# A change to a kernel

A Trainium2 kernel in Tile. Each change is traced through the code before it is run; then its result is given, and at the end why.

## The inputs

From the reference program:

~~~python
D_MODEL = 1024
BATCH = 1
SEQ = 256
DEPTH = 2
H_A = 8
D_A = 64
H_I = 4
D_I = 64
TOPK_MAX = 256
H_B = 4
D_B = 64
D_FF = 2816
CONV_W = 3
PLE_DIM = 256
ROPE_THETA = 10000.0
Q_BLOCK = 128
EPS = 1e-6
W_A = H_A * D_A
W_B = H_B * 2 * D_B
N_IN = W_A + D_A + D_A + H_I * D_I + D_I + H_I + 2 * (H_B * 2 * D_B) + W_B + 2 * D_MODEL
kernel_name = 'hybrid_dsa_diffattn_convffn_ple'
_drawn_inputs = setup_inputs
def setup_inputs(seed: int = 0) -> dict:
    key = jax.random.key(seed)
    ks = jax.random.split(key, 24)
    f32 = jnp.float32
    def nrm(k, shape, scale):
        return jax.random.normal(k, shape, f32) * scale
    def gain(k, shape):
        return 1.0 + 0.05 * jax.random.normal(k, shape, f32)
    return {
        'x': nrm(ks[0], (BATCH, SEQ, D_MODEL), 1.0),
        'p': nrm(ks[1], (DEPTH, BATCH, SEQ, PLE_DIM), 1.0),
        'g_mix_norm': gain(ks[2], (DEPTH, D_MODEL)),
        'w_in': nrm(ks[3], (DEPTH, D_MODEL, N_IN), D_MODEL ** -0.5),
        'g_qa': gain(ks[4], (DEPTH, D_A)),
        'g_ka': gain(ks[5], (DEPTH, D_A)),
        'g_qb': gain(ks[6], (DEPTH, D_B)),
        'g_kb': gain(ks[7], (DEPTH, D_B)),
        'lam_q1': nrm(ks[8], (DEPTH, D_B), 0.1),
        'lam_k1': nrm(ks[9], (DEPTH, D_B), 0.1),
        'lam_q2': nrm(ks[10], (DEPTH, D_B), 0.1),
        'lam_k2': nrm(ks[11], (DEPTH, D_B), 0.1),
        'g_subln': gain(ks[12], (DEPTH, 2 * D_B)),
        'w_branch_a': nrm(ks[13], (DEPTH, W_A, D_MODEL), W_A ** -0.5),
        'w_branch_b': nrm(ks[14], (DEPTH, W_B, D_MODEL), W_B ** -0.5),
        'w_out': nrm(ks[15], (DEPTH, D_MODEL, D_MODEL), D_MODEL ** -0.5),
        'g_ffn_norm': gain(ks[16], (DEPTH, D_MODEL)),
        'w_up': nrm(ks[17], (DEPTH, D_MODEL, 2 * D_FF), D_MODEL ** -0.5),
        'conv_w': nrm(ks[18], (DEPTH, CONV_W, 2 * D_FF), CONV_W ** -0.5),
        'conv_b': nrm(ks[19], (DEPTH, 2 * D_FF), 0.02),
        'w_down': nrm(ks[20], (DEPTH, D_FF, D_MODEL), D_FF ** -0.5),
        'g_ple_norm': gain(ks[21], (DEPTH, D_MODEL)),
        'w_ple_gate': nrm(ks[22], (DEPTH, D_MODEL, D_MODEL), D_MODEL ** -0.5),
        'w_ple_proj': nrm(ks[23], (DEPTH, PLE_DIM, D_MODEL), PLE_DIM ** -0.5),
    }
def setup_inputs(seed=0):
    import zlib
    import numpy as np
    out = dict(_drawn_inputs(seed))
    spreads = {}
    factors = {'g_qa': 6.04,
     'g_ka': 5.461,
     'lam_q1': 3.551,
     'lam_k2': 3.165,
     'conv_b': 2.766,
     'g_ple_norm': 4.495}
    for name, (base, spread) in spreads.items():
        noise = np.random.default_rng([zlib.crc32(name.encode()), seed]).standard_normal(out[name].shape)
        drawn = base * np.exp(spread * noise) if base else spread * noise
        out[name] = __import__('jax').numpy.asarray(drawn.astype(out[name].dtype))
    for name, factor in factors.items():
        out[name] = (out[name] * factor).astype(out[name].dtype)
    return out
~~~

## The kernel

This version passes the check below. Parts that the changes do not touch are left out, as marked.

~~~python
import math
from contextlib import ExitStack
import concourse.bass as bass
import concourse.tile as tile
from concourse import mybir
from concourse.masks import make_identity
from concourse._compat import with_exitstack
F32 = mybir.dt.float32
F32R = mybir.dt.float32r
BF16 = mybir.dt.bfloat16
AF = mybir.ActivationFunctionType
ALU = mybir.AluOpType
AX = mybir.AxisListType
PSUM = bass.MemoryType.PSUM
P = 128
L = 256
D = 1024
DEPTH = 2
DFF = 2816
NF = DFF // P
KD = D // P
TOPK = 64
EPS = 1e-6
NEG = -1.0e30
SENT = -3.0e38
SENT_T = -2.0e38
C_IDX, C_QB, C_KB, C_VB, C_QA, C_G, C_BR, C_OUT, C_PP, C_UP, C_DN, C_PG = (
    0, 4, 8, 12, 16, 20, 36, 44, 52, 54, 98, 120)
NCHUNK = 128
CW = 1024
RAWS, SPLITS, AHEAD = 5, 7, 5
NALL = DEPTH * NCHUNK
N_IDX = 452
NBLK = 18
N_WARM = (7, 2)
HALF = [slice(0, 512), slice(512, D)]
LIMIT_US = 3.5
LAG_US = 0.25
SIDE_US = 2
P_TOPK = 2
MA, MB = 0.9, 0.9
EXP_US = (1.75, 2.2)
BANK_US = 0.9
ORDER_A = [(0, 1), (1, 1), (0, 0), (1, 0)]
ORDER_B = [(0, 1), (0, 0), (1, 1), (1, 0)]
TAIL_K = 4
T_AT = 1
BEHIND_US = 2
MORE = (1, 2)
TAB_US = 1.8
MID_N = 3
MID_0 = 2
MID_M = 2
MID_P = 2
POOL_0 = 6
NONE = (0.0, 0.0, 0.0)
class Room:
    def __init__(self, n):
        self.n = n
class Side:
    def __init__(self):
        self.threads = []
        self.pe = self.dve = self.act = self.exp = 0.0
        self.free, self.taken = [0.0] * 4, 0
    def room(self, n):
        return all(self.free[(self.taken + j) % 4] <= self.pe for j in range(n))
    def spawn(self, gen, prio=1):
        self.threads.append([prio, gen, 0.0, 0])
        self.threads.sort(key=lambda t: t[0])
    def work(self, pe=0.0, dve=0.0, act=0.0):
        self.pe += pe
        if dve:
            self.dve = max(self.dve, self.pe) + dve
        if act:
            self.act = max(self.act, self.pe) + act
    def tick(self):
        start = self.pe
        for t in list(self.threads):
# ... lines 79 to 105 left out
            if dve or act:
                t[2] = end + LAG_US
    def until(self, done):
        while not done():
            assert self.threads
            self.tick()
            self.pe += 0.5
@with_exitstack
def decoder_kernel(ctx: ExitStack, tc: tile.TileContext, x, pT, ws, fc, tb, gf, rope, out):
    nc = tc.nc
    const = ctx.enter_context(tc.tile_pool(name="const", bufs=1))
    wpool = ctx.enter_context(tc.tile_pool(name="wpool", bufs=1))
    blk = ctx.enter_context(tc.tile_pool(name="blk", bufs=NBLK))
    sm = ctx.enter_context(tc.tile_pool(name="sm", bufs=2))
    T2 = dict(tag="t2", bufs=10)
    ps_acc = ctx.enter_context(tc.tile_pool(name="ps_acc", bufs=4, space=PSUM))
    ps_tp = ctx.enter_context(tc.tile_pool(name="ps_tp", bufs=4, space=PSUM))
    ctx.enter_context(tc.manual_schedule())
    side = Side()
    h = const.tile([P, 2, D], F32, name="h")
    xv = x.rearrange("(i p) d -> p i d", p=P)
    fcs = [const.tile([P, 193], F32, name=f"fc{l}") for l in range(DEPTH)]
    nc.scalar.dma_start(fcs[0][:, 0:16], fc[0][:, 0:16])
    warm = sm.tile([P, 1024], BF16, name="warm", **T2)
    nc.vector.memset(warm, 0.0)
    mhalf = const.tile([P, 8], F32, name="mhalf")
    nc.vector.memset(mhalf, -0.5)
    nc.scalar.activation(sm.tile([P, 8], F32, name="pw", bufs=4), mhalf, AF.Copy)
    ident = const.tile([P, P], F32, name="ident")
    make_identity(nc, ident)
    wps = ps_acc.tile([P, 512], F32, name="acc")
    def warm_up(n):
        for _ in range(n):
            nc.tensor.matmul(wps, warm[:, :P], warm[:, :512], start=True, stop=True)
# ... lines 140 to 142 left out
    def on_pool(c):
        return C_UP + POOL_0 <= c < C_DN
    def dma_next(step=CW):
        l, c = divmod(nx["dma"], NCHUNK)
        raw = wpool.tile([P, CW], F32, name="raw", bufs=RAWS)
        for a in range(0, CW, step):
            nc.sync.dma_start(raw[:, a:a + step], ws[l, c][:, a:a + step])
        raws[nx["dma"]] = raw
        nx["dma"] += 1
    def split_hi():
        raw = raws[nx["hi"]]
        wh = wpool.tile([P, CW], F32R, name="wh", bufs=SPLITS)
        wl = wpool.tile([P, CW], F32R, name="wl", bufs=SPLITS)
        parts[nx["hi"]] = (wh, wl)
        nc.scalar.activation(wh, raw, AF.Copy)
        side.work(act=0.95)
        nx["hi"] += 1
    def split_lo():
        raw = raws.pop(nx["lo"])
        wh, wl = parts[nx["lo"]]
# ... lines 163 to 173 left out
    def split_piece(a, n):
        if a == 0:
            parts[nx["hi"]] = (wpool.tile([P, CW], F32R, name="wh", bufs=SPLITS),
                               wpool.tile([P, CW], F32R, name="wl", bufs=SPLITS))
        raw, (wh, wl) = raws[nx["hi"]], parts[nx["hi"]]
        nc.scalar.activation(wh[:, a:a + n], raw[:, a:a + n], AF.Copy)
        nc.vector.tensor_sub(wl[:, a:a + n], raw[:, a:a + n], wh[:, a:a + n].bitcast(F32))
        if a + n == CW:
            raws.pop(nx["lo"])
            nx["hi"] += 1
            nx["lo"] += 1
            dma_next()
    def prepare(n_lo, n_hi):
        while nx["lo"] < min(n_lo, NALL):
            if nx["hi"] == nx["lo"]:
                split_hi()
            split_lo()
        while nx["hi"] < min(n_hi, NALL):
            split_hi()
    def chunk(l, c):
        nx["cur"] = nx["held"] = idx = l * NCHUNK + c
        prepare(idx + 1, idx + 1)
        return parts.pop(idx)
    def tick():
        side.tick()
        if nx["cur"] >= 2:
            n = min(nx["lo"] + 2, nx["cur"] + AHEAD, nx["held"] + SPLITS - 1)
            prepare(n, n + 1)
    def stream(l, c0, n=512):
        cur = {}
        def w(q):
            c, r = divmod(q, 2)
            if c not in cur:
                cur[c] = chunk(l, c0 + c)
            wh, wl = cur[c]
            return wh[:, r * 512:r * 512 + n], wl[:, r * 512:r * 512 + n]
        return w
# ... lines 211 to 214 left out
    tbs = [sm.tile([P, 512], F32, name=f"tbl{l}", **T2) for l in range(1)]
    rp = const.tile([P, 2, 2, 64], F32, name="rp")
    def load_tables():
        nc.sync.dma_start(rp, rope)
        nc.sync.dma_start(tbs[0], tb[0])
        nc.sync.dma_start(fcs[0][:, 16:], fc[0][:, 16:])
        nc.sync.dma_start(fcs[1], fc[1])
# ... lines 222 to 225 left out
    cm = const.tile([P, L], F32, name="cm")
# ... lines 227 to 229 left out
    identb = const.tile([P, P], BF16, name="identb")
    nc.gpsimd.tensor_copy(identb, ident)
    cmb = const.tile([P, P], BF16, name="cmb")
    nc.gpsimd.tensor_copy(cmb, cm[:, P:])
    def rpow(dst, src, mul, add):
        n = src.shape[-1]
        t = sm.tile([P, 8], F32, name="pw", bufs=4)
        nc.gpsimd.tensor_scalar(t[:, :n], src, mul, add, op0=ALU.mult, op1=ALU.add)
        nc.gpsimd.tensor_tensor(dst, t[:, :n], mhalf[:, :n], op=ALU.pow)
    def sq_half(ss, hf, tiles=(0, 1)):
        for i in tiles:
            junk = sm.tile([P, 512], F32, name="junk", **T2)
            nc.scalar.activation(junk, h[:, i, HALF[hf]], AF.Square, scale=1.0 / 32, accum_out=ss[hf][:, i:i + 1])
    def new_ss():
        return [sm.tile([P, 2], F32, name=f"ss{a}") for a in range(2)]
    def rstd(ss, c=slice(0, 2)):
        rs = sm.tile([P, 2], F32, name="rstd", bufs=2)[:, c]
        t = sm.tile([P, 2], F32, name="sst", bufs=2)[:, c]
        nc.gpsimd.tensor_scalar(t, ss[0][:, c], 1.0, EPS, op0=ALU.mult, op1=ALU.add)
        nc.gpsimd.tensor_tensor(t, t, ss[1][:, c], op=ALU.add)
        nc.gpsimd.tensor_tensor(rs, t, mhalf[:, c], op=ALU.pow)
        return rs
    def b4(name, dt=F32):
        return blk.tile([P, 4, L], dt, tag="blk", name=name)
    def tp(shape):
        side.free[side.taken % 4] = side.pe + BANK_US
        side.taken += 1
        return ps_tp.tile(shape, F32, name="tp")
    class HL:
        def __init__(self, name, n=KD):
            self.t = [b4(name, F32R).rearrange("p (k a) t -> p k a t", a=2) for _ in range(n // 2)]
        def hi(self, k):
            return self.t[k // 2][:, k % 2, 0, :]
        def lo(self, k):
            return self.t[k // 2][:, k % 2, 1, :]
        def pair(self, k):
            return self.t[k // 2][:, k % 2, :, :]
        def two(self, k, cols=slice(0, L)):
            return (self.t[k // 2][:, :, a, cols] for a in range(2))
    def split_T2(srcs, hf, k0, scale, x, between=None):
        hi, lo = x.two(4 * hf + k0)
        n = 1 if callable(scale) else 2
# ... lines 272 to 279 left out
        for a in range(0, 2, n):
# ... lines 281 to 284 left out
            if between:
                between(a)
    def split_T(srcs, hf, scale, x):
        for k0 in (0, 2):
            split_T2(srcs, hf, k0, scale, x)
    def split_T_side(srcs, hf, scale, x, flag):
        for k0 in (0, 2):
            yield Room(2 if callable(scale) else 1)
            split_T2(srcs, hf, k0, scale, x)
            yield 0.45, 0.8, 0.3
        flags.add(flag)
    flags = set()
    def gemm_a(x, ks, weights, n, evict, mid=None, before_evict=None, outer=0, quiet=False):
        acc = [ps_acc.tile([P, 512], F32, name="acc") for _ in range(2)]
        nk = len(ks)
        first = nk - outer
        steps = [(q, (0, 1)) for q in range(first)] + [(q, (i,)) for i in range(2) for q in range(first, nk)]
        done = 0
        for s, (q, tiles) in enumerate(steps):
            if mid and s in mid:
                mid[s]()
            wh, wl = weights(q)
            if q >= first:
                nx["held"] = nx["cur"] - (nk - 1) // 2 + q // 2 if tiles[0] else nx["cur"] - (q - first) // 2
            for i in tiles:
                a, b = x.hi(ks[q])[:, i * P:(i + 1) * P], x.lo(ks[q])[:, i * P:(i + 1) * P]
                o = acc[i][:, :n]
                nc.tensor.matmul(o, a, wh, start=q == 0, stop=False)
                nc.tensor.matmul(o, a, wl, start=False, stop=False)
                nc.tensor.matmul(o, b, wh, start=False, stop=q == nk - 1)
                side.pe += 0.65
                done += 1
            if q == nk - 1:
                if before_evict and 1 in tiles:
                    before_evict()
                for i in tiles:
                    evict(i, acc[i])
            if done % 4 == 0 and not quiet:
                tick()
    def tables(l, t):
# ... lines 325 to 327 left out
        for gi, nm in enumerate(("qa", "ka", "qb", "kb")):
            rt[nm] = sm.tile([P, 2, 2, 64], F32, name=f"rt_{nm}", bufs=1)
        gsub = sm.tile([P, 1], F32, name="gsub")
        nlam = sm.tile([P, 1], F32, name="nlam")
        env = dict(rt=rt, gsub=gsub, nlam=nlam)
        def work():
            for nm in ("ka", "qb", "kb", "qa"):
                gi = ("qa", "ka", "qb", "kb").index(nm)
                g = t[:, gi * 64:(gi + 1) * 64]
                nc.vector.tensor_mul(rt[nm][:, :, 0, :], rp[:, :, 0, :], g.unsqueeze(1).broadcast_to([P, 2, 64]))
                for a, b in ((0, 32), (32, 0)):
                    nc.vector.tensor_mul(rt[nm][:, :, 1, a:a + 32], rp[:, :, 1, a:a + 32],
                                         g[:, b:b + 32].unsqueeze(1).broadcast_to([P, 2, 32]))
            yield 0.0, TAB_US, 0.0
            nc.vector.tensor_scalar(gsub, f[:, 192:193], 1.0 - lam_init, None, op0=ALU.mult)
            lm = sm.tile([P, 4], F32, name="lm")
            lj = sm.tile([P, 2, 64], F32, name="lj", bufs=1)
            lv = t[:, 256:512].rearrange("p (a b) -> p a b", b=64)
            nc.vector.tensor_mul(lj, lv[:, 0:2, :], lv[:, 2:4, :])
            nc.vector.reduce_sum(lm[:, 0:2], lj, axis=AX.X)
            nc.scalar.activation(lm[:, 2:4], lm[:, 0:2], AF.Exp)
            yield 0.0, 0.5, 0.1
            nc.vector.tensor_sub(nlam, lm[:, 3:4], lm[:, 2:3])
            nc.vector.tensor_scalar(nlam, nlam, -lam_init, None, op0=ALU.add)
        return env, work()
    def rope_rows(dst, src, n, tabs, i, dup=False):
        m1 = sm.tile([P, 8, 64], F32, name="m1", **T2)[:, :n, :]
        m2 = sm.tile([P, 8, 64], F32, name="m2", **T2)[:, :n, :]
        tA = tabs[:, i, 0, :].unsqueeze(1)
        nc.vector.tensor_mul(m1, src, tA.broadcast_to([P, n, 64]))
        for a, b in ((0, 32), (32, 0)):
            tB = tabs[:, i, 1, a:a + 32].unsqueeze(1)
            nc.vector.tensor_mul(m2[:, :, a:a + 32], src[:, :, b:b + 32], tB.broadcast_to([P, n, 32]))
        if dup:
            nc.vector.tensor_add(dst, m1.broadcast_to([P, 2, 64]), m2.broadcast_to([P, 2, 64]))
        else:
            nc.vector.tensor_add(dst, m1, m2)
    def head_ss(src, n):
        sq = sm.tile([P, 8, 64], F32, name="sq", **T2)[:, :n, :]
        ss = sm.tile([P, 8], F32, name="hss", bufs=3)
        nc.scalar.activation(sq, src, AF.Square)
        nc.vector.reduce_sum(ss[:, :n], sq, axis=AX.X)
        return ss[:, :n]
    def transposed(srcs, nb, dst):
        for b0 in range(0, nb, 2):
            n = min(2, nb - b0)
            pt = tp([P, 2, L])
            for j in range(n):
                for i in range(2):
                    nc.tensor.transpose(pt[:, j, i * P:(i + 1) * P],
                                        srcs[i][:, (b0 + j) * P:(b0 + j + 1) * P], ident)
            nc.scalar.activation(dst[:, b0:b0 + n, :], pt[:, :n, :], AF.Copy)
# ... lines 380 to 382 left out
    def begin(k0):
        split_T2([h[:, i, HALF[0]] for i in range(2)], 0, k0, lambda k: g0[:, k:k + 1], u,
                 lambda j: split_piece(j * 512, 512))
# ... lines 386 to 389 left out
    for l in range(DEPTH):
# ... lines 391 to 396 left out
        def mid():
            for k0 in (0, 2):
                split_T2([h[:, i, HALF[1]] for i in range(2)], 1, k0, lambda k: g_mix[:, k:k + 1], u)
                if l == 0:
                    prepare(3 + k0 // 2, 3 + k0 // 2)
            if l:
                norm()
        def more():
            prepare(nx["lo"] + MORE[0], nx["lo"] + MORE[1])
        def norm():
            if l == 0:
                side.dve += BEHIND_US
                side.spawn(th, 0)
                sq_half(ss, 0)
            sq_half(ss, 1)
            st["rs"] = rstd(ss)
            st["rsh"] = sm.tile([P, 2], F32, name="rsh")
            nc.gpsimd.tensor_scalar(st["rsh"], st["rs"], 0.5, None, op0=ALU.mult)
        def project(c0, n, name, mid=None):
            pr = [sm.tile([P, 512], F32, name=f"pr{name}", **T2) for _ in range(2)]
            def ev(i, acc):
                nc.scalar.activation(pr[i][:, :n], acc[:, :n], AF.Copy, scale=st["rs"][:, i:i + 1])
            gemm_a(u, range(KD), stream(l, c0, n), n, ev, mid)
            return pr
        kT = sm.tile([P, L], F32, name="kT", bufs=1)
        kiT = sm.tile([P, L], F32, name="kiT", bufs=1)
        va = sm.tile([P, 2, 64], F32, name="va", bufs=1)
        qT, rqs, mask = {}, {}, [None, None]
        def index_side(pi):
            kk, iq, wvs = [], [], []
            for i in range(2):
                v = pi[i]
                nc.scalar.activation(va[:, i, :], v[:, 64:128], AF.Copy)
                kki = sm.tile([P, 4, 64], F32, name="kk")
                rope_rows(kki[:, 0:2, :], v[:, 0:64].unsqueeze(1), 1, rt["ka"], i, dup=True)
                rope_rows(kki[:, 2:4, :], v[:, 384:448].unsqueeze(1), 1, rt["i"], i, dup=True)
                rk = sm.tile([P, 1], F32, name="rk")
                rpow(rk, head_ss(v[:, 0:64].unsqueeze(1), 1), 1.0 / 64, EPS)
                iqi = sm.tile([P, 4, 64], F32, name="iq")
                rope_rows(iqi, v[:, 128:384].rearrange("p (a b) -> p a b", b=64), 4, rt["i"], i)
                nc.scalar.activation(kki[:, 0:2, :], kki[:, 0:2, :], AF.Copy, scale=rk)
                wv = sm.tile([P, 4], F32, name="wv")
                nc.vector.tensor_scalar(wv, v[:, 448:452], 0.0625, None, op0=ALU.mult)
                kk.append(kki.rearrange("p a b -> p (a b)"))
                iq.append(iqi.rearrange("p a b -> p (a b)"))
                wvs.append(wv)
                yield 0.0, 2.8, 0.0
            yield Room(2)
            pt = tp([P, 2, L])
            for j in range(2):
                for i in range(2):
                    nc.tensor.transpose(pt[:, j, i * P:(i + 1) * P], kk[i][:, j * P:(j + 1) * P], ident)
            nc.scalar.activation(kT, pt[:, 0, :], AF.Copy)
            nc.scalar.activation(kiT, pt[:, 1, :], AF.Copy)
            iqT = sm.tile([P, 2, L], F32, name="iqT", **T2)
            transposed(iq, 2, iqT)
            yield 0.9, 0.0, 1.2
            rels = []
            for i in range(2):
                S = P * (i + 1)
                yield Room(2)
                rel = b4("rel")[:, :, :S]
                ps = [tp([P, 2, L]) for _ in range(2)]
                for b in range(2):
                    for r in range(2):
                        nc.tensor.matmul(ps[r][:, b, :S], iqT[r * 64:(r + 1) * 64, b, i * P:(i + 1) * P],
                                         kiT[r * 64:(r + 1) * 64, :S], start=True, stop=True)
                for r in range(2):
                    nc.scalar.activation(rel[:, r:4:2, :], ps[r][:, :, :S], AF.Relu)
                rels.append(rel)
                yield 0.85 * (i + 1), 0.0, 0.9
            side.spawn(select_side(rels, wvs), P_TOPK)
        def select_side(rels, wvs):
            scs = []
            for i in range(2):
                S = P * (i + 1)
                sc = sm.tile([P, L], F32, name="sc")[:, :S]
# ... lines 474 to 480 left out
            m8 = [sm.tile([P, 8], F32, name=f"m8{i}", bufs=1) for i in range(2)]
# ... lines 482 to 488 left out
            for i in range(2):
                S = P * (i + 1)
                mk = sm.tile([P, L], BF16, name=f"mk{i}", bufs=1)[:, :S]
# ... lines 492 to 499 left out
        def heads_side(pr, nm, is_q):
            rows, rq = [], []
            for i in range(2):
                v = pr[i].rearrange("p (a b) -> p a b", b=64)
                q = sm.tile([P, 512], F32, name="qr", **T2)
                q3 = q.rearrange("p (a b) -> p a b", b=64)
                r_ = sm.tile([P, 8], F32, name="rq", bufs=6)
                if is_q:
                    rope_rows(q3, v, 8, rt[nm], i)
                    rpow(r_, head_ss(v, 8), 1.0, 64 * EPS)
                else:
                    rpow(r_, head_ss(v, 8), 1.0 / 64, EPS)
                    rope_rows(q3, v, 8, rt[nm], i)
                    nc.vector.tensor_mul(q3, q3, r_.unsqueeze(2).broadcast_to([P, 8, 64]))
                rows.append(q)
                rq.append(r_.rearrange("p (b r) -> p r b", r=2))
                yield 0.0, (3.4 if nm == "kb" else 2.2), 0.0
            rqs[nm] = rq
            yield Room(2)
            qT[nm] = b4("qT")
            transposed(rows, 4, qT[nm])
            yield 0.9, 0.0, 1.0
            flags.add(nm)
        def maps(qn, product, i, hq, mk):
            S = P * (i + 1)
            n = mk.shape[1]
            mx, nb, sums = (sm.tile([P, 2, 2], F32, name=nm, bufs=4) for nm in ("mx", "nb", "sums"))
            rq = rqs[qn][i][:, :, 2 * hq:2 * hq + 2]
            pe = b4("pe")[:, :, :S]
            pss = [tp([P, 2, L]) for _ in range(2)]
            mk2 = mk.unsqueeze(1).broadcast_to([P, 2, n])
            for r in range(2):
                nc.tensor.matmul(pss[r][:, :, S - n:S], identb, mk2, start=True, stop=False, skip_group_check=True)
            for m in range(2):
                for r in range(2):
                    product(pss[r][:, m, :S], 2 * hq + m, r, slice(i * P, (i + 1) * P), S)
            for r in range(2):
                nc.vector.reduce_max(mx[:, r, :], pss[r][:, :, :S], axis=AX.X)
            nc.vector.scalar_tensor_tensor(nb, mx, -1.0, rq, op0=ALU.mult, op1=ALU.mult)
            for r in range(2):
                for m in range(2):
                    nc.scalar.activation(pe[:, 2 * m + r, :], pss[r][:, m, :S], AF.Exp,
                                         bias=nb[:, r, m:m + 1], scale=rq[:, r, m:m + 1],
                                         accum_out=sums[:, r, m:m + 1])
            return pe, sums
        def ptrans(src, nh, i):
            nb = i + 1
            n = nh * nb
            dst = blk.tile([P, 8, P], F32, tag="blk", name="pt")
            for a in range(0, n, 4):
                w = min(4, n - a)
                pt = tp([P, 4, P])
                for j in range(w):
                    hh, sb = divmod(a + j, nb)
                    nc.tensor.transpose(pt[:, j, :], src[:, hh, sb * P:(sb + 1) * P], ident)
                nc.scalar.activation(dst[:, a:a + w, :], pt[:, :w, :], AF.Copy)
            return dst
        ob = blk.tile([P, 2, 512], F32, tag="blk", name="ob")
        def product_b(o_, b, r, ts, S):
            rs_ = slice(r * 64, (r + 1) * 64)
            nc.tensor.matmul(o_, qT["qb"][rs_, b, ts], qT["kb"][rs_, b, :S], start=False, stop=True,
                             skip_group_check=True)
        def product_a(o_, b, r, ts, S):
            rs_ = slice(r * 64, (r + 1) * 64)
            nc.tensor.matmul(o_, qT["qa"][rs_, b, ts], kT[rs_, :S], start=False, stop=True, skip_group_check=True)
        def mixer_b(hq, i):
            while not {"qb", "kb"} <= flags:
                yield NONE
            yield Room(2)
            pe, sums = maps("qb", product_b, i, hq, cmb)
            yield 0.9 + 0.9 * i, 0.8 + 0.6 * i, MA + MB * i, EXP_US[i]
            rcp = sm.tile([P, 2, 2], F32, name="rcp", bufs=4)
            cf = sm.tile([P, 2], F32, name="cf", bufs=4)
            nc.vector.reciprocal(rcp, sums)
            nc.vector.scalar_tensor_tensor(cf, rcp[:, 1, :], nlam, sums[:, 0, :], op0=ALU.mult, op1=ALU.mult)
            for m in range(2):
                nc.vector.scalar_tensor_tensor(pe[:, 2 * m, :], pe[:, 2 * m + 1, :], cf[:, m:m + 1],
                                               pe[:, 2 * m, :], op0=ALU.mult, op1=ALU.add)
            yield 0.0, 0.7 + 0.3 * i, 0.0
            while "vb" not in flags:
                yield NONE
            yield Room(1)
            pt = ptrans(pe[:, 0:4:2, :], 2, i)
            yield 0.25 + 0.25 * i, 0.0, 0.3 + 0.2 * i
            yield Room(1)
            po = tp([P, 4, P])[:, 0:2, :]
            for m in range(2):
                b = 2 * hq + m
                for sb in range(i + 1):
                    nc.tensor.matmul(po[:, m, :], pt[:, m * (i + 1) + sb, :],
                                     vb[sb][:, b * P:(b + 1) * P], start=sb == 0, stop=sb == i)
            sq = sm.tile([P, 2, P], F32, name="osq", **T2)
            ss_ = sm.tile([P, 2], F32, name="oss")
            for m in range(2):
                nc.scalar.activation(sq[:, m, :], po[:, m, :], AF.Square, accum_out=ss_[:, m:m + 1])
            r1 = rcp[:, 0, :]
            for _ in range(2):
                nc.vector.tensor_mul(ss_, ss_, r1)
            ff = sm.tile([P, 2], F32, name="ff")
            rpow(ff, ss_, 1.0 / P, EPS)
            yield 0.4 * (i + 1), 0.5, 1.6
            nc.vector.tensor_mul(ff, ff, r1)
            nc.vector.tensor_mul(ob[:, i, hq * 256:(hq + 1) * 256].rearrange("p (b c) -> p b c", c=P), po,
                                 ff.unsqueeze(2).broadcast_to([P, 2, P]))
            yield 0.0, 0.4, 0.0
            flags.add(("b", hq, i))
        o = {}
        def o_parts():
            if not o:
                o["x"] = HL("o")
            return o["x"]
        def mixer_a(hq, i):
            while not {"qa", "mask"} <= flags:
                yield NONE
            yield Room(2)
            pe, sums = maps("qa", product_a, i, hq, mask[i])
            yield 0.9 + 0.9 * i, 0.8 + 0.6 * i, MA + MB * i, EXP_US[i]
            rcp = sm.tile([P, 2, 2], F32, name="rcp", bufs=4)
            nc.vector.reciprocal(rcp, sums)
            for hh in range(4):
                nc.vector.tensor_scalar(pe[:, hh, :], pe[:, hh, :], rcp[:, hh % 2, hh // 2:hh // 2 + 1], None,
                                        op0=ALU.mult)
            yield 0.0, 0.9 + 0.3 * i, 0.0
            yield Room(i + 1)
            pt = ptrans(pe, 4, i)
            yield 0.5 + 0.5 * i, 0.0, 0.5 + 0.5 * i
            yield Room(1)
            nb = i + 1
            ptv = pt[:, :4 * nb, :].rearrange("p (m r s) t -> p m r s t", r=2, s=nb)
            po = tp([P, 2, L])[:, 0, :].rearrange("p (m t) -> p m t", t=P)
            for sb in range(nb):
                for r in range(2):
                    nc.tensor.matmul(po[r * 64:(r + 1) * 64], va[:, sb, :], ptv[:, :, r, sb, :],
                                     start=sb == 0, stop=sb == i)
            x = o_parts()
            hi, lo = x.two(2 * hq, slice(i * P, (i + 1) * P))
            nc.scalar.activation(hi, po, AF.Copy)
            nc.vector.tensor_sub(lo, po, hi.bitcast(F32))
            yield 0.85 * nb, 0.4, 0.35
            flags.add(("a", hq, i))
        def o_side():
            while not {("b", hq, i) for hq, i in ORDER_B} <= flags:
                yield NONE
            for k0 in (0, 2):
                yield Room(1)
                split_T2([ob[:, 0, :], ob[:, 1, :]], 1, k0, gsub, o_parts())
                yield 0.45, 0.8, 0.3
            flags.add("ob")
        pi = project(C_IDX, N_IDX, "i", {MID_N: mid} if l else {MID_0: mid, 6: norm, 7: more})
        side.spawn(index_side(pi), 0)
        side.spawn(heads_side(project(C_QB, 512, "q"), "qb", True), 0)
        side.spawn(heads_side(project(C_KB, 512, "q"), "kb", False), 0)
        for hq, i in ORDER_B:
            side.spawn(mixer_b(hq, i), 1)
        vb = project(C_VB, 512, "v")
        flags.add("vb")
        side.spawn(o_side(), 1)
        side.spawn(heads_side(project(C_QA, 512, "q"), "qa", True), 0)
        for hq, i in ORDER_A:
            side.spawn(mixer_a(hq, i), 1)
        tg = {}
        for g in (1, 0):
            for hf in range(2):
                tg[g, hf] = blk.tile([P, 2, 512], F32, tag="blk", name="tg")
                def ev(i, acc):
                    nc.scalar.activation(tg[g, hf][:, i, :], acc, AF.Tanh, scale=st["rsh"][:, i:i + 1])
                gemm_a(u, range(KD), stream(l, C_G + 8 * (1 - g) + 4 * hf), 512, ev)
        side.until(lambda: "ob" in flags)
        for hf in range(2):
            def ev_b(i, acc):
                t_ = tg[1, hf][:, i, :]
                nc.vector.scalar_tensor_tensor(t_, t_, 1.0, acc, op0=ALU.add, op1=ALU.mult)
                side.work(dve=0.6)
            gemm_a(o["x"], range(4, 8), stream(l, C_BR + 2 * hf), 512, ev_b)
        side.until(lambda: {("a", hq, i) for hq, i in ORDER_A} <= flags)
        px = sm.tile([P, 2, L], F32, name="px", **T2)
        nc.scalar.dma_start(px, pT[l])
        m = HL("m")
        msrc = [[tg[0, hf][:, i, :] for i in range(2)] for hf in range(2)]
        for hf in range(2):
            def ev_a(i, acc):
                t_ = tg[0, hf][:, i, :]
                nc.vector.scalar_tensor_tensor(t_, t_, 1.0, acc, op0=ALU.add, op1=ALU.mult)
                nc.vector.tensor_add(t_, t_, tg[1, hf][:, i, :])
                side.work(dve=1.2)
            if hf:
                side.spawn(split_T_side(msrc[0], 0, 0.5, m, "m0"))
            gemm_a(o["x"], range(4), stream(l, C_BR + 4 + 2 * hf), 512, ev_a)
        side.until(lambda: "m0" in flags)
        ss = new_ss()
        pxs = HL("px", 2)
        u = HL("u")
        gb = blk.tile([P, D], F32, tag="blk", name="gb")
        nc.scalar.dma_start(gb, gf[l])
        un = []
        def ev_n(i, acc):
            nc.vector.tensor_add(h[:, i, HALF[1]], h[:, i, HALF[1]], acc)
            sq_half(ss, 1, (i,))
            rs = rstd(ss, slice(i, i + 1))
            un.append(blk.tile([P, 2, 512], F32, tag="blk", name="un"))
            for hf in range(2):
                nc.vector.scalar_tensor_tensor(un[i][:, hf, :], h[:, i, HALF[hf]], rs, gb[:, HALF[hf]],
                                               op0=ALU.mult, op1=ALU.mult)
        def ffn_T(i, hf):
            for k in (0, 2):
                pt = tp([P, 4, P])[:, 0:2, :]
                for j in range(2):
                    nc.tensor.transpose(pt[:, j, :], un[i][:, hf, (k + j) * P:(k + j + 1) * P], ident)
                hi, lo = u.two(4 * hf + k, slice(i * P, (i + 1) * P))
                nc.scalar.activation(hi, pt, AF.Copy)
                nc.vector.tensor_sub(lo, pt, hi.bitcast(F32))
        for hf in range(2):
            def ev(i, acc):
                nc.vector.tensor_add(h[:, i, HALF[hf]], h[:, i, HALF[hf]], acc)
            def mid_m():
                split_T(msrc[1], 1, 0.5, m)
            if hf:
                pxh, pxl = pxs.two(0)
                nc.scalar.activation(pxh, px, AF.Copy)
                nc.vector.tensor_sub(pxl, px, pxh.bitcast(F32))
                gemm_a(m, range(KD), stream(l, C_OUT + 4), 512, ev_n, {13: lambda: ffn_T(0, 0)}, outer=KD)
            else:
                gemm_a(m, range(KD), stream(l, C_OUT), 512, ev, {MID_M: mid_m})
                sq_half(ss, 0)
        pp = [blk.tile([P, 2, 512], F32, tag="blk", name="pp") for _ in range(2)]
        pw = stream(l, C_PP)
        ffn_T(0, 1)
        full = []
        for hf in range(2):
            gemm_a(pxs, range(2), lambda q: pw(2 * hf + q), 512, lambda i, acc: full.append((hf, i, acc)),
                   before_evict=lambda: ffn_T(1, hf), quiet=True)
        for hf, i, acc in full:
            nc.scalar.activation(pp[hf][:, i, :], acc, AF.Copy, scale=0.5)
        gx = []
        made = {}
        def part_products(c, acc, ks):
            wh, wl = (t.rearrange("p (k f) -> p k f", f=P) for t in made[c])
            for k in ks:
                nc.tensor.matmul(acc, wh[:, k, :], u.pair(k), start=k == 0, stop=False)
            for k in ks:
                nc.tensor.matmul(acc[:, 0, :], wl[:, k, :], u.hi(k), start=False, stop=k == KD - 1)
        def products(c):
            if c - C_UP >= 2:
                made[c] = chunk(l, c)
                acc = tp([P, 2, L])
                part_products(c, acc, range(KD))
                return acc
            if c == C_UP:
                cs = (c, c + 1)
                for c_ in cs:
                    made[c_] = chunk(l, c_)
                accs = [tp([P, 2, L]) for _ in cs]
                for ks in (range(KD // 2), range(KD // 2, KD)):
                    for c_, acc in zip(cs, accs):
                        part_products(c_, acc, ks)
                made["accs"] = accs
            return made["accs"][c - C_UP]
        def start(acc, w, c, act_too):
            pu = acc[:, 0, :]
            cl = sm.tile([P, L], F32, name="cl", bufs=3)
            nc.scalar.activation(cl, acc[:, 1, :], AF.Copy)
            act_too()
            nc.vector.tensor_add(pu, pu, cl)
            nc.scalar.activation(c, pu, AF.Identity, bias=w[:, 3:4], scale=w[:, 2:3])
            def taps():
                for sh in (1, 2):
                    nc.vector.scalar_tensor_tensor(c[:, sh:], pu[:, :L - sh], w[:, 2 - sh:3 - sh], c[:, sh:],
                                                   op0=ALU.mult, op1=ALU.add)
            return taps
        def gated(cc, g):
            hi, lo = g.two(0)
            yield lambda: nc.scalar.activation(cc[0], cc[0], AF.Gelu_apprx_tanh)
            yield lambda: nc.vector.tensor_mul(cc[1], cc[1], cc[0])
            yield lambda: nc.scalar.activation(hi, cc[1], AF.Copy)
            yield lambda: nc.vector.tensor_sub(lo, cc[1], hi.bitcast(F32))
        def nothing():
            pass
        last = l == DEPTH - 1
        steps, taps = [nothing] * 4, nothing
        for fb in range(NF):
            if fb == NF - 4 and not last:
                tbl = sm.tile([P, 512], F32, name="tbl", **T2)
                nc.scalar.dma_start(tbl, tb[l + 1])
            if fb % 2 == 0:
                cc = [sm.tile([P, 2, L], F32, name="cv", **T2) for _ in range(2)]
# ... lines 785 to 807 left out
        def wdn(c):
            if c not in dn:
                dn[c] = chunk(l, C_DN + c)
            return dn[c]
        def down_side(u):
            split_gen = split_T_side([h[:, i, HALF[0]] for i in range(2)], 0, lambda k: g_ple[:, k:k + 1], u, "d0")
            yield from split_gen
            sq_half(ss, 0)
            yield 0.0, 0.0, 1.1
        for hf in range(2):
            acc = [ps_acc.tile([P, 512], F32, name="acc") for _ in range(2)]
# ... lines 819 to 837 left out
        def mid_p():
            split_T([h[:, i, HALF[1]] for i in range(2)], 1, lambda k: g_ple[:, k:k + 1], u)
            sq_half(ss, 1)
            rs = rstd(ss)
            rg["rs"] = sm.tile([P, 2], F32, name="rsg")
            nc.gpsimd.tensor_scalar(rg["rs"], rs, 0.5, None, op0=ALU.mult)
        def gate(i, cols, hf, acc):
            hv = h[:, i, cols]
            n = acc.shape[1]
            off = cols.start - 512 * hf
            sg = sm.tile([P, 512], F32, name="sg", **T2)[:, :n]
            nc.scalar.activation(sg, acc, AF.Tanh, scale=rg["rs"][:, i:i + 1])
            nc.vector.scalar_tensor_tensor(sg, sg, 1.0, pp[hf][:, i, off:off + n], op0=ALU.add, op1=ALU.mult)
            nc.vector.tensor_add(hv, hv, sg)
            if last:
                nc.sync.dma_start(out[i * P:(i + 1) * P, cols], hv)
        gemm_a(u, range(KD), stream(l, C_PG), 512, lambda i, acc: gate(i, HALF[0], 0, acc), {MID_P: mid_p})
        if not last:
            nxt, nss = HL("u"), new_ss()
            g_nxt = fcs[l + 1][:, 0:8]
            def nxt_side():
                yield from split_T_side([h[:, i, HALF[0]] for i in range(2)], 0, lambda k: g_nxt[:, k:k + 1],
                                        nxt, "n0")
                sq_half(nss, 0)
                yield 0.0, 0.0, 1.1
            side.spawn(nxt_side())
            gemm_a(u, range(KD), stream(l, C_PG + 4), 512, lambda i, acc: gate(i, HALF[1], 1, acc))
            u, ss = nxt, nss
        else:
            pieces = [(i, c, ps_acc.tile([P, 512], F32, name="acc")[:, :256]) for i in range(2) for c in range(2)]
            def part(piece, ks, cs):
                i, c, acc = piece
                for k in ks:
                    a, b = u.hi(k)[:, i * P:(i + 1) * P], u.lo(k)[:, i * P:(i + 1) * P]
                    w0 = k % 2 * 512 + c * 256
                    wh, wl = (w[:, w0:w0 + 256] for w in cs[k // 2])
                    nc.tensor.matmul(acc, a, wh, start=k == 0, stop=False)
                    nc.tensor.matmul(acc, a, wl, start=False, stop=False)
                    nc.tensor.matmul(acc, b, wh, start=False, stop=k == KD - 1)
            cs = []
            for k0 in range(0, KD - TAIL_K, 2):
                cs.append(chunk(l, C_PG + 4 + k0 // 2))
                for piece in pieces:
                    part(piece, (k0, k0 + 1), cs)
                side.pe += 2.6
                tick()
            cs += [chunk(l, C_PG + 4 + k0 // 2) for k0 in range(KD - TAIL_K, KD, 2)]
            for piece in pieces:
                part(piece, range(KD - TAIL_K, KD), cs)
                i, c, acc = piece
                gate(i, slice(512 + c * 256, 768 + c * 256), 1, acc)
def _layout(np, inp):
    def kc(w):
        return w.reshape(w.shape[0] // P, P, w.shape[1])
    def a_chunks(w):
        k, n = w.shape
        w = kc(w).reshape(k // P, P, n // 512, 512).transpose(2, 0, 1, 3)
        w = w.reshape(-1, P, 512)
        return w.reshape(-1, 2, P, 512).transpose(0, 2, 1, 3).reshape(-1, P, CW)
    ws = []
    for l in range(DEPTH):
        w_in = inp["w_in"][l]
        parts = []
        wi = np.concatenate([w_in[:, 512:964], np.zeros((D, 512 - N_IDX), np.float32)], axis=1)
        parts.append(a_chunks(wi))
        for c0, c1 in ((964, 1476), (1476, 1988), (1988, 2500), (0, 512), (3524, 4548), (2500, 3524)):
            parts.append(a_chunks(w_in[:, c0:c1]))
        a, b = a_chunks(inp["w_branch_a"][l]), a_chunks(inp["w_branch_b"][l])
        parts += [b, a]
        parts.append(a_chunks(inp["w_out"][l]))
        parts.append(a_chunks(inp["w_ple_proj"][l]))
        up = inp["w_up"][l].reshape(KD, P, 2, NF, P).transpose(3, 2, 1, 0, 4)
        parts.append(up.reshape(2 * NF, P, CW))
        parts.append(a_chunks(inp["w_down"][l]))
        parts.append(a_chunks(inp["w_ple_gate"][l]))
        ws.append(np.concatenate(parts, axis=0))
    ws = np.stack(ws)
    fc = []
    tb = []
    gf = []
    for l in range(DEPTH):
        cw = np.concatenate([inp["conv_w"][l], inp["conv_b"][l][None]], axis=0)
        cw = cw.reshape(4, 2 * NF, P).transpose(2, 1, 0).reshape(P, -1)
        gs = [inp[k][l].reshape(KD, P).T for k in ("g_mix_norm", "g_ple_norm")]
        fc.append(np.concatenate(gs + [cw, inp["g_subln"][l].reshape(P, 1)], axis=1))
        row = np.concatenate([inp[k][l] for k in ("g_qa", "g_ka", "g_qb", "g_kb",
                                                  "lam_q1", "lam_q2", "lam_k1", "lam_k2")])
        tb.append(np.broadcast_to(row[None], (P, 512)))
        gf.append(np.broadcast_to(inp["g_ffn_norm"][l][None], (P, D)))
    pT = inp["p"][:, 0].transpose(0, 2, 1).reshape(DEPTH, 2, P, L).transpose(0, 2, 1, 3)
    inv = (1.0 / (np.float32(10000.0) ** (np.arange(0, 64, 2, dtype=np.float32) / np.float32(64)))).astype(np.float32)
    ang = np.arange(L, dtype=np.float32)[:, None] * inv[None, :]
    c, s = np.cos(ang).astype(np.float32), np.sin(ang).astype(np.float32)
    rope = np.stack([np.concatenate([c, c], 1), np.concatenate([-s, s], 1)], axis=1)
    rope = rope.reshape(2, P, 2, 64).transpose(1, 0, 2, 3)
    return {"x": inp["x"][0], "pT": pT, "ws": ws, "fc": np.stack(fc), "tb": np.stack(tb), "gf": np.stack(gf), "rope": rope}
def kernel(**inputs):
# ... lines 935 to 940 left out
    for name, a in _layout(np, inp).items():
        a = np.ascontiguousarray(a)
        arrays[name] = a
        args.append(nc.dram_tensor(name, a.shape, mybir.dt.from_np(a.dtype), kind="ExternalInput").ap())
    out = nc.dram_tensor("out", (L, D), F32, kind="ExternalOutput").ap()
# ... lines 946 to 950 left out
~~~

## The check

Each version is built for the chip and then run in the instruction-level simulator with its race detector on. The run must end, and the outputs must be finite and agree with the reference within bounds. A version can fail by a data race, a semaphore race, a deadlock, NaN or inf, wrong values, a read of memory that it has not written, or a refusal by the build. The simulator fills memory that was never written with NaN and refuses most reads of bytes that still belong to an earlier tile. Tile gives a tile its slot at its first write; tiles of one tag take their slots in the order in which the code first writes them, while other ready work may be reordered; a deadlock over slots is found when the kernel is built.

## Change 1, to the kernel above

~~~diff
--- before.py
+++ after.py
@@ -41,8 +41,6 @@
 MA, MB = 0.9, 0.9
 EXP_US = (1.75, 2.2)
 BANK_US = 0.9
-ORDER_A = [(0, 1), (1, 1), (0, 0), (1, 0)]
-ORDER_B = [(0, 1), (0, 0), (1, 1), (1, 0)]
 TAIL_K = 4
 T_AT = 1
 BEHIND_US = 2
@@ -520,7 +518,7 @@
             transposed(rows, 4, qT[nm])
             yield 0.9, 0.0, 1.0
             flags.add(nm)
-        def maps(qn, product, i, hq, mk):
+        def scores(qn, product, i, hq, mk):
             S = P * (i + 1)
             n = mk.shape[1]
             mx, nb, sums = (sm.tile([P, 2, 2], F32, name=nm, bufs=4) for nm in ("mx", "nb", "sums"))
@@ -528,20 +526,33 @@
             pe = b4("pe")[:, :, :S]
             pss = [tp([P, 2, L]) for _ in range(2)]
             mk2 = mk.unsqueeze(1).broadcast_to([P, 2, n])
-            for r in range(2):
-                nc.tensor.matmul(pss[r][:, :, S - n:S], identb, mk2, start=True, stop=False, skip_group_check=True)
+            for a in range(2):
+                for r in range(2):
+                    rows = slice(64 * (r ^ a), 64 * (r ^ a) + 64)
+                    nc.tensor.matmul(pss[r][:, :, S - n:S], identb[rows, :], mk2[rows], start=a == 0, stop=False,
+                                     skip_group_check=True)
             for m in range(2):
                 for r in range(2):
                     product(pss[r][:, m, :S], 2 * hq + m, r, slice(i * P, (i + 1) * P), S)
-            for r in range(2):
-                nc.vector.reduce_max(mx[:, r, :], pss[r][:, :, :S], axis=AX.X)
-            nc.vector.scalar_tensor_tensor(nb, mx, -1.0, rq, op0=ALU.mult, op1=ALU.mult)
-            for r in range(2):
-                for m in range(2):
-                    nc.scalar.activation(pe[:, 2 * m + r, :], pss[r][:, m, :S], AF.Exp,
-                                         bias=nb[:, r, m:m + 1], scale=rq[:, r, m:m + 1],
-                                         accum_out=sums[:, r, m:m + 1])
-            return pe, sums
+            def exps():
+                for r in range(2):
+                    nc.vector.reduce_max(mx[:, r, :], pss[r][:, :, :S], axis=AX.X)
+                nc.vector.scalar_tensor_tensor(nb, mx, -1.0, rq, op0=ALU.mult, op1=ALU.mult)
+                for r in range(2):
+                    for m in range(2):
+                        nc.scalar.activation(pe[:, 2 * m + r, :], pss[r][:, m, :S], AF.Exp,
+                                             bias=nb[:, r, m:m + 1], scale=rq[:, r, m:m + 1],
+                                             accum_out=sums[:, r, m:m + 1])
+                return pe, sums
+            return exps
+        def maps(ready, qn, product, hq, mk, rest, prio):
+            while not ready():
+                yield NONE
+            yield Room(4)
+            todo = [scores(qn, product, i, hq, mk(i)) for i in (1, 0)]
+            for i, exps in zip((1, 0), todo):
+                side.spawn(rest(hq, i, *exps()), prio)
+            yield 2.0, 2.2, 2 * MA + MB, sum(EXP_US)
         def ptrans(src, nh, i):
             nb = i + 1
             n = nh * nb
@@ -562,12 +573,7 @@
         def product_a(o_, b, r, ts, S):
             rs_ = slice(r * 64, (r + 1) * 64)
             nc.tensor.matmul(o_, qT["qa"][rs_, b, ts], kT[rs_, :S], start=False, stop=True, skip_group_check=True)
-        def mixer_b(hq, i):
-            while not {"qb", "kb"} <= flags:
-                yield NONE
-            yield Room(2)
-            pe, sums = maps("qb", product_b, i, hq, cmb)
-            yield 0.9 + 0.9 * i, 0.8 + 0.6 * i, MA + MB * i, EXP_US[i]
+        def mixer_b(hq, i, pe, sums):
             rcp = sm.tile([P, 2, 2], F32, name="rcp", bufs=4)
             cf = sm.tile([P, 2], F32, name="cf", bufs=4)
             nc.vector.reciprocal(rcp, sums)
@@ -608,12 +614,7 @@
             if not o:
                 o["x"] = HL("o")
             return o["x"]
-        def mixer_a(hq, i):
-            while not {"qa", "mask"} <= flags:
-                yield NONE
-            yield Room(2)
-            pe, sums = maps("qa", product_a, i, hq, mask[i])
-            yield 0.9 + 0.9 * i, 0.8 + 0.6 * i, MA + MB * i, EXP_US[i]
+        def mixer_a(hq, i, pe, sums):
             rcp = sm.tile([P, 2, 2], F32, name="rcp", bufs=4)
             nc.vector.reciprocal(rcp, sums)
             for hh in range(4):
@@ -638,7 +639,7 @@
             yield 0.85 * nb, 0.4, 0.35
             flags.add(("a", hq, i))
         def o_side():
-            while not {("b", hq, i) for hq, i in ORDER_B} <= flags:
+            while not {("b", hq, i) for hq in range(2) for i in range(2)} <= flags:
                 yield NONE
             for k0 in (0, 2):
                 yield Room(1)
@@ -649,14 +650,14 @@
         side.spawn(index_side(pi), 0)
         side.spawn(heads_side(project(C_QB, 512, "q"), "qb", True), 0)
         side.spawn(heads_side(project(C_KB, 512, "q"), "kb", False), 0)
-        for hq, i in ORDER_B:
-            side.spawn(mixer_b(hq, i), 1)
+        for hq in range(2):
+            side.spawn(maps(lambda: {"qb", "kb"} <= flags, "qb", product_b, hq, lambda i: cmb, mixer_b, 1), 1)
         vb = project(C_VB, 512, "v")
         flags.add("vb")
         side.spawn(o_side(), 1)
         side.spawn(heads_side(project(C_QA, 512, "q"), "qa", True), 0)
-        for hq, i in ORDER_A:
-            side.spawn(mixer_a(hq, i), 1)
+        for hq in range(2):
+            side.spawn(maps(lambda: {"qa", "mask"} <= flags, "qa", product_a, hq, lambda i: mask[i], mixer_a, 1), 1)
         tg = {}
         for g in (1, 0):
             for hf in range(2):
@@ -671,7 +672,7 @@
                 nc.vector.scalar_tensor_tensor(t_, t_, 1.0, acc, op0=ALU.add, op1=ALU.mult)
                 side.work(dve=0.6)
             gemm_a(o["x"], range(4, 8), stream(l, C_BR + 2 * hf), 512, ev_b)
-        side.until(lambda: {("a", hq, i) for hq, i in ORDER_A} <= flags)
+        side.until(lambda: {("a", hq, i) for hq in range(2) for i in range(2)} <= flags)
         px = sm.tile([P, 2, L], F32, name="px", **T2)
         nc.scalar.dma_start(px, pT[l])
         m = HL("m")
@@ -717,7 +718,7 @@
                 pxh, pxl = pxs.two(0)
                 nc.scalar.activation(pxh, px, AF.Copy)
                 nc.vector.tensor_sub(pxl, px, pxh.bitcast(F32))
-                gemm_a(m, range(KD), stream(l, C_OUT + 4), 512, ev_n, {13: lambda: ffn_T(0, 0)}, outer=KD)
+                gemm_a(m, range(KD), stream(l, C_OUT + 4), 512, ev_n, {14: lambda: ffn_T(0, 0)}, outer=KD)
             else:
                 gemm_a(m, range(KD), stream(l, C_OUT), 512, ev, {MID_M: mid_m})
                 sq_half(ss, 0)
@@ -727,7 +728,7 @@
         full = []
         for hf in range(2):
             gemm_a(pxs, range(2), lambda q: pw(2 * hf + q), 512, lambda i, acc: full.append((hf, i, acc)),
-                   before_evict=lambda: ffn_T(1, hf), quiet=True)
+                   {1: lambda: ffn_T(1, 0)} if hf else None, lambda: hf and ffn_T(1, 1), quiet=True)
         for hf, i, acc in full:
             nc.scalar.activation(pp[hf][:, i, :], acc, AF.Copy, scale=0.5)
         gx = []
@@ -864,13 +865,14 @@
             gemm_a(u, range(KD), stream(l, C_PG + 4), 512, lambda i, acc: gate(i, HALF[1], 1, acc))
             u, ss = nxt, nss
         else:
-            pieces = [(i, c, ps_acc.tile([P, 512], F32, name="acc")[:, :256]) for i in range(2) for c in range(2)]
+            pieces = [(i, c, n, ps_acc.tile([P, 512], F32, name="acc")[:, :n])
+                      for i, c, n in ((0, 0, 512), (1, 0, 256), (1, 256, 256))]
             def part(piece, ks, cs):
-                i, c, acc = piece
+                i, c, n, acc = piece
                 for k in ks:
                     a, b = u.hi(k)[:, i * P:(i + 1) * P], u.lo(k)[:, i * P:(i + 1) * P]
-                    w0 = k % 2 * 512 + c * 256
-                    wh, wl = (w[:, w0:w0 + 256] for w in cs[k // 2])
+                    w0 = k % 2 * 512 + c
+                    wh, wl = (w[:, w0:w0 + n] for w in cs[k // 2])
                     nc.tensor.matmul(acc, a, wh, start=k == 0, stop=False)
                     nc.tensor.matmul(acc, a, wl, start=False, stop=False)
                     nc.tensor.matmul(acc, b, wh, start=False, stop=k == KD - 1)
@@ -884,8 +886,8 @@
             cs += [chunk(l, C_PG + 4 + k0 // 2) for k0 in range(KD - TAIL_K, KD, 2)]
             for piece in pieces:
                 part(piece, range(KD - TAIL_K, KD), cs)
-                i, c, acc = piece
-                gate(i, slice(512 + c * 256, 768 + c * 256), 1, acc)
+                i, c, n, acc = piece
+                gate(i, slice(512 + c, 512 + c + n), 1, acc)
 def _layout(np, inp):
     def kc(w):
         return w.reshape(w.shape[0] // P, P, w.shape[1])
~~~

### Trace

1. The hunks, in order.
 - Constants: `ORDER_A` and `ORDER_B` are removed.
 - `maps` becomes `scores`, which returns a closure `exps`. The mask matmul is split into two 64-row halves. Touched: `tp` tiles (4 PSUM banks), `identb`, `mk`, tags `mx`/`nb`/`sums` (4 slots each) and `pe` in `blk`.
 - A new generator `maps(...)` takes two query tiles at once, with `Room(4)` and `side.spawn(rest(...))`.
 - `mixer_b` and `mixer_a` now receive `pe, sums`.
 - `o_side`, the spawns and `until` use `range(2)` pairs.
 - `ffn_T(0, 0)` moves from step 13 to 14. `ffn_T(1, 0)` moves into the hf=1 call of the `pxs` gemm, where `ffn_T(1, 1)` already was.
 - Last-layer `pieces`: three accumulators of 512, 256 and 256 columns replace four of 256.

2. Removed names. The printed uses of `ORDER_A` and `ORDER_B` were the spawns, `o_side` and `until`, and each is rewritten. The set {0,1}×{0,1} has the same four pairs, and the flags `("b", hq, i)` and `("a", hq, i)` are still added at the end of the mixers. `MA`, `MB` and `EXP_US` are still defined and used.

3. Values of the split mask matmul. For r=0, a=0 the rows are 0..63: `identb[0:64, :]` is [64,128] and `mk2[0:64]` is [64,2,n]. The product puts mk[t] on output rows 0..63 and 0 on rows 64..127. `start=a == 0` clears the bits of the whole bank in all four quadrants, and sets them on the 2n columns. At a=1 the rows are 64..127 and `start=False`, so mk is added to the zeros there and 0 is added above. The masked entries are finite where -1e30 is the fill, so no 0·inf arises. For r=1 the halves come in the other order, with the same sum.

4. Columns outside the mask. In mixer_b with i=1, S=256 and n=128, so columns 0..127 of each m have clear bits after the first start. `product` with `start=False` overwrites them, and it accumulates on columns 128..255. The two m regions lie in one bank (2·256·4 = 2048 bytes), and only one start occurs per bank. Nothing is cleared late.

5. Legality: both operands start at partition 0 or 64, both SBUF and both bf16, K=64; the output is fp32 at partition 0 with at most 512 columns. The producers of `identb` and `cmb` are printed and come before. That mk for mixer_a is written before use is guarded by `"mask"` in flags; its writes are in left-out lines of `select_side`.

6. Can two row tiles write one bank at once? The Trainium skill's PSUM page says that different row tiles may not access one bank at the same time, and that software must see to it. The order per tile is: (row 0, bank A), (row 64, bank B), (row 64, bank A), (row 0, bank B), then the products (row 0, A), (row 64, B).
 - The third follows the second on the same rows, and the second started after the first with equal length. The TensorE page states that matmuls start and end in program order, so bank A's first write is over.
 - The first product sits behind the fourth on row 0, so bank A's third is over.
 - The second product starts no earlier than the first product, which waited for the fourth on row 0, so bank B is clear.
 The exclusive-or `r ^ a` yields this alternation; no overlap is found.

7. Closure timing. `todo` calls `scores` for i=1 and i=0, and then `exps()` runs for i=1 and i=0 with no yield between. PE writes four `tp` tiles; DVE and ACT read each of them afterwards. `mx`, `nb` and `sums` belong to each call's own scope, so `exps` of i=1 reads its own. The lambdas `lambda i: mask[i]` and `ready` are evaluated inside the same layer, because `until` finishes the mixers before the layer goes on.

8. Do four `tp` tiles at once lock the pool of four? In `mixer_b`, `po = tp(...)` is written, then comes `yield 0.4 * (i + 1), 0.5, 1.6`, and only afterwards does `tensor_mul(ob..., po, ...)` read it. If `maps` ran in that gap, its fourth tile would need a slot while `po` holds one, and the last read of `po` comes later on DVE, behind a `reduce_max` that waits for that tile. That would be a cycle only if no other slot could come free first. The guard is `yield Room(4)`, which asks that all four `free` estimates be past; in the lines shown, `tp()` sets them to `side.pe + BANK_US`, with `BANK_US` = 0.9 µs. The gap is at least about 1.85 µs by the act estimate. The estimate alone therefore does not exclude it.

9. When is a `maps` pending beside a live `po`? For mixer_b, hq=0 and hq=1 become ready together, since both wait on `{"qb", "kb"}`. The hq=1 generator stands before the newly spawned rests at equal priority. The rests need a reciprocal step, then `ptrans`, then `po`, and each step costs a yield, so hq=1 tends to be issued first. For mixer_a, `maps` needs `"qa"`, which follows a further projection of eight steps (about 10 µs) plus two 2.2 µs DVE pieces, and `"mask"`. Mixer_b rests can still run near then. `tick` is partly left out, so which thread goes first is not visible. This stays possible and not shown.

10. `sums`, `rcp` and `blk`. With two heads and two tiles, four `sums` are live, matching bufs=4; a fifth (mixer_a) needs only the first rest step of mixer_b. `rcp` in mixer_b lives to its end; mixer_a's allocation follows the same pattern as before. For `blk`: u 4, o 4, tg at most 3 while u lives, qT 1, ob 1, pe 4 and pt 1 make 18, equal to `NBLK`. The fourth `tg` is first written only after the last read of u, which frees four. The count holds.

11. Spawning inside `tick`: the loop runs over `list(self.threads)`, so adding threads is safe. A spawned rest has its arguments already, and its first DVE read of `sums` comes after the Exp instructions in the code; Tile orders the cross-engine read.

12. `ffn_T`. With `outer=KD`, first=0, steps 0..7 are tile 0 and 8..15 tile 1; `ev_n(0)` runs at step 7, before 14, so `un[0]` exists. `un[1]` is made at step 15. In the `pxs` loop there are two steps per call. For hf=1, the mid at s=1 does `ffn_T(1, 0)` and `before_evict` does `ffn_T(1, 1)`; for hf=0 the lambda returns 0. All four (i, hf) pairs are written before `products(C_UP)` reads u. The positional arguments match `mid` and `before_evict`.

13. Tail pieces. c takes 0, 0 and 256 as element offsets; `w0 = k % 2 * 512 + c`, and w0+n reaches at most 1024 = CW. The gate columns are 512..1024 for i=0, then 512..768 and 768..1024 for i=1, which cover both rows once. With n=512 an accumulator fills exactly 2 KiB, `sg` is [P,512], and off=0 with `pp[1]` in range. Three `ps_acc` tiles fit in four.

14. Weighing. The values, bits, columns and coverage check out. The riskiest new access is the four simultaneous `tp` tiles against a live `po`; `Room(4)` and thread order guard it, and a slot deadlock is the leading alternative. The second risk is the row-tile split, which the `r ^ a` alternation closes. The forecast is a pass with moderate confidence.

Verdict before the run: it passes the check (chance of passing: 64 in 100).

### Result

The version failed with a data race.

~~~text
PsumBankConflict: PSUM bank conflict (core 0): PE WRITE(tp_814) and the earlier PE WRITE(tp_814) both use PSUM bank 6, partitions 0-31, and nothing orders them: the earlier instruction is PE instruction #296 and engine PE is only synchronized with PE instructions through #250. PSUM collision: two Tensor Engine matmuls from different row tiles (stationary operands at SBUF partitions 0 and 64, tiling mode 64x128) write the same PSUM bank quadrant (partitions 0-127 and 0-127) without ordering. The PE array runs different row tiles of one tiling mode concurrently; on trn2 this is NRT error 1004 (PSUM_COLLISION) at 4 or more fp32 columns per matmul and silently wrong sums at 1-2 columns.
Prior Instruction I-816 :  PE Matmult out=[dt.float32@tp_814_set+128:[[512, 128], [256, 2], [1, 128]]] in=[dt.bfloat16@cmb_126_set:[[128, 64], [0, 2], [1, 128]], dt.bfloat16@identb_124_set:[[128, 64], [1, 128]]] start_tensor_calc=True stop_tensor_calc=False tile_size=(64, 128) tile_position=(0, 0) ldweights=False 
Current Instruction I-818 :  PE Matmult out=[dt.float32@tp_814_set+128:[[512, 128], [256, 2], [1, 128]]] in=[dt.bfloat16@cmb_126_set+8192:[[128, 64], [0, 2], [1, 128]], dt.bfloat16@identb_124_set+8192:[[128, 64], [1, 128]]] start_tensor_calc=False stop_tensor_calc=False tile_size=(64, 128) tile_position=(64, 0) ldweights=False 
~~~

## Why change 1 failed

Another version passed the same check. Against the failing version:

~~~diff
--- before.py
+++ after.py
@@ -521,19 +521,17 @@
         def scores(qn, product, i, hq, mk):
             S = P * (i + 1)
             n = mk.shape[1]
-            mx, nb, sums = (sm.tile([P, 2, 2], F32, name=nm, bufs=4) for nm in ("mx", "nb", "sums"))
+            mx, nb, sums = (sm.tile([P, 2, 2], F32, name=nm, bufs=8) for nm in ("mx", "nb", "sums"))
             rq = rqs[qn][i][:, :, 2 * hq:2 * hq + 2]
             pe = b4("pe")[:, :, :S]
             pss = [tp([P, 2, L]) for _ in range(2)]
             mk2 = mk.unsqueeze(1).broadcast_to([P, 2, n])
-            for a in range(2):
-                for r in range(2):
-                    rows = slice(64 * (r ^ a), 64 * (r ^ a) + 64)
-                    nc.tensor.matmul(pss[r][:, :, S - n:S], identb[rows, :], mk2[rows], start=a == 0, stop=False,
-                                     skip_group_check=True)
-            for m in range(2):
-                for r in range(2):
-                    product(pss[r][:, m, :S], 2 * hq + m, r, slice(i * P, (i + 1) * P), S)
+            for r in range(2):
+                nc.tensor.matmul(pss[r][:, :, S - n:S], identb, mk2, start=True, stop=False, skip_group_check=True)
+            def products():
+                for m in range(2):
+                    for r in range(2):
+                        product(pss[r][:, m, :S], 2 * hq + m, r, slice(i * P, (i + 1) * P), S)
             def exps():
                 for r in range(2):
                     nc.vector.reduce_max(mx[:, r, :], pss[r][:, :, :S], axis=AX.X)
@@ -544,15 +542,18 @@
                                              bias=nb[:, r, m:m + 1], scale=rq[:, r, m:m + 1],
                                              accum_out=sums[:, r, m:m + 1])
                 return pe, sums
-            return exps
+            return products, exps
         def maps(ready, qn, product, hq, mk, rest, prio):
             while not ready():
                 yield NONE
             yield Room(4)
             todo = [scores(qn, product, i, hq, mk(i)) for i in (1, 0)]
-            for i, exps in zip((1, 0), todo):
-                side.spawn(rest(hq, i, *exps()), prio)
+            for products, _ in todo:
+                products()
+            got = [exps() for _, exps in todo]
             yield 2.0, 2.2, 2 * MA + MB, sum(EXP_US)
+            for i, g in zip((1, 0), got):
+                side.spawn(rest(hq, i, *g), prio)
         def ptrans(src, nh, i):
             nb = i + 1
             n = nh * nb
~~~

The mask product was split by stationary rows. For i=1 and r=0, `rows = slice(64 * (r ^ a), 64 * (r ^ a) + 64)` gives rows 0..63 at a=0 and rows 64..127 at a=1, both written to `pss[0][:, :, S - n:S]`. These are I-816, at `tile_position=(0, 0)`, and I-818, at `tile_position=(64, 0)`: 2·128 = 256 columns of one bank, `tp_814`, in mixer_b's `cmb` case.

The deciding rule stands in the message and on the Trainium skill's PSUM page: different row tiles may not write one bank at once, and software must synchronise them. Only the other bank's matmul stands between the two; PE was synchronised only through #250, the earlier write being #296.

Hunk 1 restores the full-height `identb, mk2` matmul, so no bank takes 64-row writes from two row tiles; `product` puts r=0 only in `pss[0]` and r=1 only in `pss[1]`. The same arrangement protected the first kernel. Hunk 1 also raises `bufs` to 8 and separates the products; hunk 2 calls `products()` for both query tiles, then both `exps()`, and moves the spawns after the yield. None of these alters which row tiles write a bank. The two-tile write is gone, which is a cure rather than silence.

On a chip, overlapping writes of this width raise error 1004. Whether the intervening row-64 matmul delays I-818 enough is not run.

The trace in hindsight. Step 6 went wrong. It found the exact pair and cited the rule, then closed it with "the second started after the first with equal length" and "bank A's first write is over". Equal length plus queue order was taken for completion. Program-order completion puts I-816's end before that of the matmul between them, but I-818 may start streaming before that matmul has drained: the TensorE page lets one matmul's drain overlap the next one's fill, and starts different row tiles about 4 ns apart. Landing in issue order does not exclude overlap. `start=a == 0` with `r ^ a` shows two row tiles per bank with no wait, which suffices under the stated rule. The same inference closed the later products there, and step 14 repeated it.

Steps 8 and 9 left a slot deadlock possible. The passing version still has `yield Room(4)`, and met no such fault; the bad thread order is not run. Step 10 found four `sums` slots enough; the repair's `bufs=8` does not show otherwise.

To carry over. When a matmul is split along its contraction rows into partial-height tiles of one tiling mode that accumulate in one PSUM bank, check that a wait or an explicit drain separates the row tiles; alternating banks on the queue gives start order, not that.
